# A change to a kernel

A Trainium2 kernel in Tile for eight cores. Each change is traced through the code before it is run; then its result is given, and at the end why.

## The inputs

From the reference program:

~~~python
D_MODEL = 2048
BATCH = 1
SEQ = 512
DEPTH = 1
CHUNK = 64
Q_BLOCK = 128
SB_HEADS = 8
SB_HEAD_DIM = 128
SB_WIDTH = SB_HEADS * SB_HEAD_DIM
SGU_GROUPS = 8
SGU_GROUP_DIM = 128
SGU_WIDTH = SGU_GROUPS * SGU_GROUP_DIM
SGU_LEN = 128
D_FF = 4 * D_MODEL
IN_COLS = 3 * SB_WIDTH + 2 * SGU_WIDTH + 2 * D_MODEL
EPS = 1e-6
kernel_name = "hybrid_stickbreak_sgu_block"
_drawn_inputs = setup_float32
def setup_float32(seed: int = 0) -> dict:
    key = jax.random.key(0)
    ks = jax.random.split(key, 16)
    f32 = jnp.float32
    nrm = lambda k, shape, s: jax.random.normal(k, shape, f32) * s
    return {
        "x": nrm(ks[0], (BATCH, SEQ, D_MODEL), 1.0),
        "g_mix": 1.0 + nrm(ks[1], (DEPTH, D_MODEL), 0.05),
        "w_in": nrm(ks[2], (DEPTH, D_MODEL, IN_COLS), D_MODEL ** -0.5),
        "g_q": 1.0 + nrm(ks[3], (DEPTH, SB_HEADS, SB_HEAD_DIM), 0.05),
        "g_k": 1.0 + nrm(ks[4], (DEPTH, SB_HEADS, SB_HEAD_DIM), 0.05),
        "sgu_ln_g": 1.0 + nrm(ks[5], (DEPTH, SGU_WIDTH), 0.05),
        "sgu_ln_b": nrm(ks[6], (DEPTH, SGU_WIDTH), 0.02),
        "w_spatial": nrm(ks[7], (DEPTH, SGU_GROUPS, SGU_LEN, SGU_LEN), SGU_LEN ** -0.5),
        "b_spatial": 1.0 + nrm(ks[8], (DEPTH, SGU_GROUPS, SGU_LEN), 0.05),
        "w_oa": nrm(ks[9], (DEPTH, SB_WIDTH, D_MODEL), SB_WIDTH ** -0.5),
        "w_ob": nrm(ks[10], (DEPTH, SGU_WIDTH, D_MODEL), SGU_WIDTH ** -0.5),
        "w_out": nrm(ks[11], (DEPTH, D_MODEL, D_MODEL), D_MODEL ** -0.5),
        "g_ff": 1.0 + nrm(ks[12], (DEPTH, D_MODEL), 0.05),
        "w_ff1": nrm(ks[13], (DEPTH, D_MODEL, D_FF), D_MODEL ** -0.5),
        "w_ff2": nrm(ks[14], (DEPTH, D_FF, D_MODEL), D_FF ** -0.5),
    }
def setup_float32(seed=0):
    import zlib
    import numpy as np
    out = dict(_drawn_inputs(seed))
    spreads = {}
    factors = {'g_q': 7.947, 'g_k': 7.617, 'sgu_ln_g': 3.799, 'sgu_ln_b': 8.0, 'b_spatial': 3.626}
    for name, (base, spread) in spreads.items():
        noise = np.random.default_rng([zlib.crc32(name.encode()), seed]).standard_normal(out[name].shape)
        drawn = base * np.exp(spread * noise) if base else spread * noise
        out[name] = __import__('jax').numpy.asarray(drawn.astype(out[name].dtype))
    for name, factor in factors.items():
        out[name] = (out[name] * factor).astype(out[name].dtype)
    return out
def setup_inputs():
    return {k: jnp.asarray(v).astype(jnp.bfloat16) for k, v in setup_float32(0).items()}
~~~

## The kernel

This version passes the check below.

~~~python
import concourse.bass as bass
from concourse import mybir
BF = mybir.dt.bfloat16
F32 = mybir.dt.float32
ALU = mybir.AluOpType
ACT = mybir.ActivationFunctionType
CORES = ("core_a", "core_b", "hbm")
GROUPS = [list(range(8))]
EPS = 1e-6
NEG = -30000.0
def input_shard_spec():
    return {
        "x": (None, None, CORES),
        "g_mix": (None, CORES),
        "g_q": (None, CORES, None),
        "g_k": (None, CORES, None),
        "sgu_ln_g": (None, CORES),
        "sgu_ln_b": (None, CORES),
        "w_spatial": (None, CORES, None, None),
        "b_spatial": (None, CORES, None),
        "w_oa": (None, None, CORES),
        "w_ob": (None, None, CORES),
        "w_out": (None, None, CORES),
        "g_ff": (None, CORES),
        "w_ff1": (None, None, CORES),
        "w_ff2": (None, None, CORES),
    }
def kernel(tc, ins, outs):
    nc = tc.nc
    PE, V, S, G, SP = nc.tensor, nc.vector, nc.scalar, nc.gpsimd, nc.sync
    out = outs[0]
    x = ins["x"]
    ET = mybir.EngineType
    DEP = mybir.DependencyInfo(mybir.DependencyClass.Sync, mybir.DependencyReason.DATA)
    with (
        tc.sbuf_pool(name="const", bufs=1) as cp,
        tc.sbuf_pool(name="acts", bufs=1) as ap_,
        tc.sbuf_pool(name="tmp", bufs=4) as tp,
        tc.psum_pool(name="mm", bufs=4) as mmp,
        tc.psum_pool(name="zz", bufs=2) as zzp,
        tc.psum_pool(name="sm", bufs=2) as smp,
        tc.manual_schedule(engines={ET.PE, ET.Activation, ET.DVE, ET.SP}),
    ):
        last = {}
        T = {}
        waiting = []
        def defer(n, fn):
            waiting.append([n, fn])
        def MM(*a, **k):
            last["pe"] = PE.matmul(*a, **k)
            for w in waiting:
                w[0] -= 1
            while waiting and waiting[0][0] <= 0:
                waiting.pop(0)[1]()
        def TR(*a):
            last["pe"] = PE.transpose(*a)
        def mm(dt=F32, shape=None):
            return mmp.tile(shape or [128, 512], dt, name="mm", tag="mm")
        def sm(shape, dt=F32):
            return smp.tile(shape, dt, name="sm", tag="sm")
        def A(i, shape, name):
            return ap_.tile(shape, BF, name=name, tag=f"A{i}")
        xo = ap_.tile([128, 4, 256], BF, name="xo")
        S.dma_start(out=xo[:], in_=x[0].rearrange("(t p) c -> p t c", p=128))
        pid = SP.partition_id()
        w_in = ins["w_in"]
        sp_loads = []
        def load_win(tile, c0, col, n):
            for kh in range(2):
                d = SP.dma_start(
                    out=tile[:, kh * 8:(kh + 1) * 8, c0:c0 + n],
                    in_=w_in[0, kh * 1024:(kh + 1) * 1024, bass.ds(pid * n + col, n)].rearrange("(k p) c -> p k c", p=128),
                )
                sp_loads.append(d)
        stag = cp.tile([128, 128], BF, name="stag")
        stag2 = cp.tile([128, 128], BF, name="stag2")
        zer = cp.tile([128, 512], BF, name="zer")
        V.memset(stag[:], 0.0)
        V.memset(zer[:], 0.0)
        S.dma_start(out=stag[0:2, :], in_=ins["g_mix"][0, :].rearrange("(k p) -> k p", p=128))
        S.preload_act_table_set("gelu_and_others")
        onesf = cp.tile([128, 128], F32, name="onesf")
        V.memset(onesf[:], 1.0)
        identf = cp.tile([128, 128], F32, name="identf")
        G.affine_select(out=identf[:], in_=onesf[:], compare_op=ALU.is_equal, fill=0.0, base=0, pattern=[[-1, 128]], channel_multiplier=1)
        ident = cp.tile([128, 128], BF, name="ident")
        V.tensor_copy(ident[:], identf[:])
        mhalf = cp.tile([128, 4], F32, name="mhalf")
        V.memset(mhalf[:], -0.5)
        V.memset(stag2[:], 0.0)
        w_ga = A(4, [128, 16, 256], "w_ga")
        w_vv = A(5, [128, 16, 256], "w_vv")
        w_qk = A(6, [128, 16, 256], "w_qk")
        w_gb = A(7, [128, 16, 256], "w_gb")
        w_u = ap_.tile([128, 16, 128], BF, name="w_u", tag="G0")
        load_win(w_ga, 0, 5120, 256)
        def load_rest(behind):
            first = len(sp_loads)
            load_win(w_qk, 0, 0, 128)
            load_win(w_qk, 128, 1024, 128)
            load_win(w_vv, 0, 2048, 128)
            load_win(w_vv, 128, 4096, 128)
            load_win(w_u, 0, 3072, 128)
            load_win(w_gb, 0, 7168, 256)
            tc.add_manual_dep(sp_loads[first].ins, behind.ins.name, DEP, reason="the x exchange goes first")
        wsp = cp.tile([128, 128], BF, name="wsp")
        rows = cp.tile([1, 1, 128], BF, name="rows")
        def load_small():
            G.dma_start(out=stag2[0:1, :], in_=ins["g_q"][0, :, :])
            G.dma_start(out=stag2[1:2, :], in_=ins["g_k"][0, :, :])
            G.dma_start(out=stag2[2:3, :], in_=ins["sgu_ln_g"][:, :])
            G.dma_start(out=stag2[3:5, :], in_=ins["g_ff"][0, :].rearrange("(k p) -> k p", p=128))
            G.dma_start(out=wsp[:], in_=ins["w_spatial"][0, 0, :, :])
            G.dma_start(out=stag2[5:6, :], in_=ins["sgu_ln_b"][:, :])
            G.dma_start(out=rows[:, 0, :], in_=ins["b_spatial"][0, :, :])
        w_ab = ap_.tile([128, 2, 8, 256], BF, name="w_ab", tag="w_ab")
        w_ob, w_oa = w_ab[:, 0], w_ab[:, 1]
        w1 = [ap_.tile([128, 16, 256], BF, name=f"w1_{i}") for i in range(4)]
        w2 = [ap_.tile([128, 8, 2, 256], BF, name="w2_0")]
        queue = []
        def later(dst, src):
            queue.append((dst, src))
        def halves(tile, src, n):
            r = src.rearrange("(k p) c -> p k c", p=128)
            for kh in range(2):
                later(tile[:, kh * n:(kh + 1) * n, :], r[:, kh * n:(kh + 1) * n, :])
        later(w_ob, ins["w_ob"][0].rearrange("(k p) c -> p k c", p=128))
        later(w_oa, ins["w_oa"][0].rearrange("(k p) c -> p k c", p=128))
        def later_wo():
            T["w_o"] = ap_.tile([128, 16, 256], BF, name="w_o", tag="w_o")
            halves(T["w_o"], ins["w_out"][0], 8)
        for i in range(4):
            halves(w1[i], ins["w_ff1"][0, :, i * 256:(i + 1) * 256], 8)
        def later_w2(i):
            for j in range(2):
                later(w2[i][:, :, j, :], ins["w_ff2"][0].rearrange("(r f j p) c -> p f j r c", r=8, f=4, j=2, p=128)[:, i, j])
        def pace(n=1):
            for _ in range(n):
                if queue:
                    dst, src = queue.pop(0)
                    d = SP.dma_start(out=dst, in_=src)
                    tc.add_manual_dep(d.ins, last["pe"].ins.name, DEP, reason="pace the weight loads")
        pc = cp.tile([128, 2], F32, name="pc")
        pc2 = cp.tile([128, 8], F32, name="pc2")
        gq = cp.tile([128, 1], F32, name="gq")
        trif = cp.tile([128, 128], F32, name="trif")
        tri = cp.tile([128, 128], BF, name="tri")
        mneg = cp.tile([128, 256], BF, name="mneg")
        nones = cp.tile([128, 128], BF, name="nones")
        epsc = cp.tile([128, 1], F32, name="epsc")
        nident = cp.tile([128, 128], BF, name="nident")
        onesm = cp.tile([128, 128], BF, name="onesm")
        gk, lng, gff, nlnb = pc2[:, 1:2], pc2[:, 2:3], pc2[:, 3:5], pc2[:, 6:7]
        G.affine_select(out=trif[:], in_=onesf[:], compare_op=ALU.is_ge, fill=0.0, base=0, pattern=[[-1, 128]], channel_multiplier=1)
        def warmup(warm, n):
            for _ in range(n):
                PE.matmul(warm[:], zer[:, 0:128], zer[:], start=True, stop=True)
        def first_consts():
            warm = zzp.tile([128, 512], F32, name="warm", tag="zz")
            warmup(warm, 4)
            ps = sm([128, 128], BF)
            TR(ps[:], stag[:], ident[:])
            V.tensor_copy(pc[:], ps[:, 0:2])
        def more_consts():
            V.tensor_scalar(tri[:], trif[:], -1.0, None, ALU.mult)
            V.memset(mneg[:, 128:256], 0.0)
            V.tensor_scalar(mneg[:, 0:128], trif[:], NEG, None, ALU.mult)
            V.memset(epsc[:], EPS)
            V.memset(onesm[:], 1.0 / 128.0)
        cur = {}
        def open_group(outs_, n):
            cur["cm"] = tc.collective(replica_groups=GROUPS, shared_outs=outs_, sems=n)
            cur["cc"] = cur["cm"].__enter__()
            cur["i"] = 0
        def close_group():
            cur["cm"].__exit__(None, None, None)
        def allgather(dst, src):
            cc, i = cur["cc"], cur["i"]
            cur["i"] += 1
            cc.remote_dma_broadcast_einops(dst, src, remote_sem=cc.sems[i], repeat="R p f -> S p R f")
            cc.wait_inc(cc.sems[i], 16, acquire=[dst])
        xT = [A(2 + h, [128, 2, 8, 2, 128], f"xT{h}") for h in range(2)]
        x_snd = ap_.tile([128, 4, 2, 128], BF, name="x_snd")
        ssq = cp.tile([128, 4], F32, name="ssq")
        ssq_all = cp.tile([128, 8, 4], F32, name="ssq_all")
        r = cp.tile([128, 4], F32, name="r")
        rT = cp.tile([128, 512], F32, name="rT")
        def xk(h, k):
            return xT[h][:, :, k // 2, k % 2, :]
        def prep(tb):
            pt = mm(BF, [128, 2, 128])
            for m in range(2):
                TR(pt[:, m, :], xo[:, tb, m * 128:(m + 1) * 128], ident[:])
            d = V.tensor_tensor(x_snd[:, tb], pt[:], pc[:].unsqueeze(2).to_broadcast([128, 2, 128]), ALU.mult)
            allgather(xT[tb // 2][:, tb % 2].rearrange("p r m t -> p r (m t)"), x_snd[:, tb].rearrange("p m t -> p (m t)"))
            jk = tp.tile([128, 256], BF, name="jk0", tag="jk", bufs=2)
            S.activation(jk[:], xo[:, tb, :], ACT.Square, accum_out=ssq[:, tb:tb + 1])
            return d
        def stat():
            V.tensor_reduce(r[:], ssq_all[:].rearrange("p r t -> p t r"), mybir.AxisListType.X, ALU.add)
            V.tensor_scalar(r[:], r[:], 1.0 / 2048.0, EPS, ALU.mult, ALU.add)
            G.tensor_tensor(r[:], r[:], mhalf[:], ALU.pow)
        rd = [cp.tile([128, 2, 2, 128], BF, name=f"rd{h}") for h in range(2)]
        def rdiag(h):
            for b in range(2):
                rc = r[:, 2 * h + b:2 * h + b + 1]
                S.mul(rd[h][:, 0, b], nident[:], rc)
                V.scalar_tensor_tensor(rd[h][:, 1, b], nident[:], rc, rd[h][:, 0, b], ALU.mult, ALU.subtract)
        def rbc(h):
            ps = sm([128, 256])
            for part in range(2):
                MM(ps[:], nones[:], rd[h][:, part].rearrange("p a b -> p (a b)"), start=(part == 0), stop=(part == 1))
            V.tensor_copy(rT[:, hs(h)], ps[:])
        def hs(h):
            return slice(h * 256, h * 256 + 256)
        def rTb(h):
            return rT[:, hs(h)].unsqueeze(1).to_broadcast([128, 2, 256])
        def proj(ps, w, h, m):
            for k in range(16):
                MM(ps, w[:, k, m * 128:(m + 1) * 128], xk(h, k), start=(k == 0), stop=(k == 15))
        tga = ap_.tile([128, 2, 2, 256], F32, name="tga")
        tgb = ap_.tile([128, 2, 2, 256], F32, name="tgb")
        def gate_evac(ps, tg, h):
            V.tensor_tensor(tg[:, h], ps[:], rTb(h), ALU.mult)
        def gate_tanh(tg, h):
            S.activation(tg[:, h], tg[:, h], ACT.Tanh, scale=0.5)
        v_sb = ap_.tile([128, 4, 128], BF, name="v_sb")
        vg = ap_.tile([128, 4, 128], F32, name="vg")
        st = cp.tile([128, 4, 2], F32, name="st")
        def vv(tb):
            ps = mm(F32, [128, 256])
            for k in range(16):
                MM(ps[:], xT[tb // 2][:, tb % 2, k // 2, k % 2, :], w_vv[:, k, :], start=(k == 0), stop=(k == 15))
            S.mul(vg[:, tb, :], ps[:, 128:256], r[:, tb:tb + 1])
            V.tensor_scalar(v_sb[:, tb, :], ps[:, 0:128], r[:, tb:tb + 1], None, ALU.mult)
        def vgelu():
            for tb in range(4):
                S.activation(vg[:, tb, :], vg[:, tb, :], ACT.Gelu, accum_out=st[:, tb, 0:1])
                jk = tp.tile([128, 128], F32, name="jk", tag="jk", bufs=2)
                V.scalar_tensor_tensor(jk[:], vg[:, tb, :], 1.0, vg[:, tb, :], ALU.mult, ALU.mult, accum_out=st[:, tb, 1:2])
        st_all = cp.tile([128, 8, 8], F32, name="st_all")
        st4 = cp.tile([128, 4, 8], F32, name="st4")
        mom = cp.tile([128, 4, 2], F32, name="mom")
        rstd = cp.tile([128, 4], F32, name="rstd")
        vn = ap_.tile([128, 4, 128], BF, name="vn")
        def ln_exchange():
            allgather(st_all[:], st[:].rearrange("p a b -> p (a b)"))
        def ln_stats():
            V.tensor_tensor(st4[:], st_all[:, 0:4, :], st_all[:, 4:8, :], ALU.add)
            V.tensor_tensor(st4[:, 0:2, :], st4[:, 0:2, :], st4[:, 2:4, :], ALU.add)
            V.tensor_tensor(mom[:].rearrange("p a b -> p (a b)"), st4[:, 0, :], st4[:, 1, :], ALU.add)
            V.tensor_scalar(mom[:], mom[:], 1.0 / 1024.0, None, ALU.mult)
            V.tensor_tensor(rstd[:], mom[:, :, 0], mom[:, :, 0], ALU.mult)
            V.tensor_tensor(rstd[:], mom[:, :, 1], rstd[:], ALU.subtract)
            V.tensor_scalar(rstd[:], rstd[:], 0.0, EPS, ALU.max, ALU.add)
            G.tensor_tensor(rstd[:], rstd[:], mhalf[:], ALU.pow)
        def ln_apply():
            for tb in range(4):
                V.tensor_scalar(vn[:, tb, :], vg[:, tb, :], mom[:, tb, 0:1], rstd[:, tb:tb + 1], ALU.subtract, ALU.mult)
        wT = cp.tile([128, 128], BF, name="wT")
        bias2 = cp.tile([128, 128], F32, name="bias2")
        def spatial_consts():
            ps = sm([128, 128], BF)
            TR(ps[:], stag2[:], ident[:])
            V.tensor_copy(pc2[:], ps[:, 0:8])
            V.tensor_scalar(gq[:], pc2[:, 0:1], 128.0 ** -0.5, None, ALU.mult)
            V.tensor_scalar(nlnb, pc2[:, 5:6], -1.0, None, ALU.mult)
        def spatial_consts1():
            ps = sm([128, 128], BF)
            TR(ps[:], wsp[:], ident[:])
            V.tensor_copy(wT[:], ps[:])
            V.memset(wT[64:128, 0:64], 0.0)
        nrow = cp.tile([128, 128], F32, name="nrow")
        def spatial_consts2():
            ps = sm([128, 2, 128])
            MM(ps[:, 0], nones[:], wT[:], start=True, stop=True)
            MM(ps[:, 1], nones[0:1, :], rows[:, 0, :], start=True, stop=True)
            V.tensor_scalar(nrow[:], ps[:, 1], -1.0, None, ALU.mult)
            V.scalar_tensor_tensor(bias2[:], ps[:, 0], nlnb, nrow[:], ALU.mult, ALU.add)
        qn = ap_.tile([128, 512], BF, name="qn")
        kn = ap_.tile([128, 512], BF, name="kn")
        qs = [None, None]
        sq = [None, None]
        def qk_evac(h, ps):
            qs[h] = tp.tile([128, 2, 256], F32, name="qs", tag="f2")
            V.tensor_tensor(qs[h][:], ps[:], rTb(h), ALU.mult)
            sq[h] = tp.tile([128, 512], BF, name="sq", tag="b1")
            S.activation(sq[h][:], qs[h][:].rearrange("p a b -> p (a b)"), ACT.Square)
        def qk_norm(h):
            ms = sm([128, 512])
            MM(ms[:], onesm[:], sq[h][:], start=True, stop=True)
            fac = tp.tile([128, 2, 256], F32, name="fac", tag="f2")
            facf = fac[:].rearrange("p a b -> p (a b)")
            S.activation(facf, ms[:], ACT.Ln, bias=epsc[:, 0:1])
            S.activation(facf, facf, ACT.Exp, scale=-0.5)
            V.scalar_tensor_tensor(qn[:, hs(h)], qs[h][:, 0, :], gq[:, 0:1], fac[:, 0, :], ALU.mult, ALU.mult)
            V.scalar_tensor_tensor(kn[:, hs(h)], qs[h][:, 1, :], gk, fac[:, 1, :], ALU.mult, ALU.mult)
        ug = ap_.tile([128, 512], F32, name="ug")
        def uproj(h):
            ps = mm(F32, [128, 256])
            proj(ps[:], w_u, h, 0)
            V.tensor_tensor(ug[:, hs(h)], ps[:], rT[:, hs(h)], ALU.mult)
        def ugelu():
            S.activation(ug[:], ug[:], ACT.Gelu)
        o_snd = ap_.tile([128, 2, 256], BF, name="o_snd")
        s_snd = ap_.tile([128, 512], BF, name="s_snd")
        def sgu():
            ps = sm([128, 4, 128])
            for b in range(4):
                MM(ps[:, b, :], vn[:, b, :], wT[:], start=True, stop=True)
            t1 = tp.tile([128, 4, 128], F32, name="t1", tag="f2")
            V.scalar_tensor_tensor(t1[:], ps[:], lng, bias2[:].unsqueeze(1).to_broadcast([128, 4, 128]), ALU.mult, ALU.add)
            for h in range(2):
                V.tensor_tensor(s_snd[:, hs(h)], t1[:, 2 * h:2 * h + 2].rearrange("p a b -> p (a b)"), ug[:, hs(h)], ALU.mult)
            for h in range(2):
                allgather(T["s_all"][:, h], s_snd[:, hs(h)])
        class Att:
            def __init__(self, h):
                self.h, self.nb = h, 2 * h + 2
                self.width = [512] * h + [384]
                self.hi, self.lo, self.at, self.z = [], [], [], []
                self.cols = []
                for sb in range(self.nb):
                    t0 = 128 if sb == self.nb - 1 else 0
                    self.cols.append((sb // 2, (sb % 2) * 256, 256 - t0, t0))
            def scores(self, p):
                h = self.h
                if h == 0:
                    zt = mm()
                else:
                    zt = zzp.tile([128, 512], F32, name="zz", tag="zz")
                self.z.append(zt)
                for sb in (2 * p, 2 * p + 1):
                    _, c0, n, t0 = self.cols[sb]
                    first = sb % 2 == 0
                    if sb >= 2 * h:
                        MM(zt[:, c0:c0 + n], ident[:], mneg[:, 0:n], start=first, stop=False, skip_group_check=True)
                        first = False
                    MM(zt[:, c0:c0 + n], kn[:, sb * 128:(sb + 1) * 128], qn[:, h * 256 + t0:h * 256 + 256], start=first, stop=True, skip_group_check=True)
            def soft(self):
                n = self.h + 1
                ms = []
                for p in range(n):
                    w, z = self.width[p], self.z[p]
                    m = tp.tile([128, 512], F32, name="att_m", tag="f2")
                    V.tensor_scalar(m[:, 0:w], z[:, 0:w], 30.0, None, ALU.min)
                    S.activation(m[:, 0:w], m[:, 0:w], ACT.Exp)
                    S.activation(m[:, 0:w], m[:, 0:w], ACT.Ln, bias=1.0)
                    ms.append(m)
                for p in range(n):
                    w, z, m = self.width[p], self.z[p], ms[p]
                    sp = tp.tile([128, 512], F32, name="att_sp", tag="f2")
                    V.tensor_tensor(sp[:, 0:w], m[:, 0:w], z[:, 0:w], ALU.max)
                    a = tp.tile([128, 512], BF, name="att_hi", tag="b1")
                    b = tp.tile([128, 512], BF, name="att_lo", tag="b1")
                    V.tensor_copy(a[:, 0:w], sp[:, 0:w])
                    V.tensor_tensor(b[:, 0:w], sp[:, 0:w], a[:, 0:w], ALU.subtract)
                    self.hi.append(a)
                    self.lo.append(b)
            def tails(self):
                nb, cols = self.nb, self.cols
                for sb in range(nb - 1, -1, -1):
                    p, c0, n, t0 = cols[sb]
                    zt = self.z[p]
                    MM(zt[:, c0:c0 + n], tri[:], self.hi[p][:, c0:c0 + n], start=False, stop=False, skip_group_check=True)
                    for s2 in range(sb + 1, nb):
                        p2, c2, n2, t2 = cols[s2]
                        d = t2 - t0
                        MM(zt[:, c0 + d:c0 + d + n2], nones[:], self.hi[p2][:, c2:c2 + n2], start=False, stop=False, skip_group_check=True)
                    MM(zt[:, c0:c0 + n], nident[:], self.lo[p][:, c0:c0 + n], start=False, stop=True, skip_group_check=True)
                    if sb % 2 == 0:
                        w = self.width[p]
                        a = tp.tile([128, 512], BF, name="att_a", tag="b1")
                        S.activation(a[:, 0:w], zt[:, 0:w], ACT.Exp)
                        self.at.insert(0, a)
            def values(self):
                h = self.h
                po = sm([128, 256])
                for sb, (p, c0, n, t0) in enumerate(self.cols):
                    MM(po[:, t0:256], v_sb[:, sb, :], self.at[p][:, c0:c0 + n], start=(sb == 0), stop=(sb == self.nb - 1))
                V.tensor_copy(o_snd[:, h, :], po[:])
                allgather(T["o_all"][:, h], o_snd[:, h, :])
        m_snd = ap_.tile([128, 2, 2, 256], BF, name="m_snd")
        m_all = [None, None]
        tas = [None, None]
        def merge_a(h):
            pa = mm(F32, [128, 2, 256])
            for m in range(2):
                for k in range(8):
                    MM(pa[:, m, :], w_oa[:, k, m * 128:(m + 1) * 128], T["o_all"][:, h, k, :], start=(k == 0), stop=(k == 7))
            tas[h] = tp.tile([128, 2, 256], F32, name="ma", tag="ta", bufs=2)
            V.scalar_tensor_tensor(tas[h][:], tga[:, h], 1.0, pa[:], ALU.add, ALU.mult)
        def merge_b(h):
            for m in range(2):
                pb = mm(F32, [128, 256])
                for k in range(8):
                    MM(pb[:], w_ob[:, k, m * 128:(m + 1) * 128], T["s_all"][:, h, k, :], start=(k == 0), stop=(k == 7))
                tb_ = tp.tile([128, 256], F32, name="mb", tag="f1", bufs=2)
                V.scalar_tensor_tensor(tb_[:], tgb[:, h, m, :], 1.0, pb[:], ALU.add, ALU.mult)
                V.tensor_tensor(m_snd[:, h, m, :], tb_[:], tas[h][:, m, :], ALU.add)
                allgather(m_all[h][:, m], m_snd[:, h, m, :])
        xn = ap_.tile([128, 4, 256], BF, name="xn")
        g_snd = ap_.tile([128, 4, 2, 128], BF, name="g_snd")
        g_all = [None, None]
        sx = cp.tile([128, 4], F32, name="sx")
        sx_all = cp.tile([128, 8, 4], F32, name="sx_all")
        rr2 = cp.tile([128, 4], F32, name="rr2")
        def wout(h):
            def send(b):
                tb = 2 * h + b
                pt = sm([128, 2, 128], BF)
                for m in range(2):
                    TR(pt[:, m, :], xn[:, tb, m * 128:(m + 1) * 128], ident[:])
                V.tensor_tensor(g_snd[:, tb], pt[:], gff.unsqueeze(2).to_broadcast([128, 2, 128]), ALU.mult)
                allgather(g_all[h][:, b], g_snd[:, tb].rearrange("p a b -> p (a b)"))
                if tb == 3:
                    allgather(sx_all[:], sx[:])
                    close_group()
            for b in range(2):
                tb = 2 * h + b
                ps = mm(F32, [128, 256])
                n = 0
                for m in range(2):
                    for rk in range(8):
                        MM(ps[:], m_all[h][:, m, rk, b * 128:(b + 1) * 128], T["w_o"][:, rk * 2 + m, :], start=(n == 0), stop=(n == 15))
                        n += 1
                V.scalar_tensor_tensor(xn[:, tb, :], ps[:], 0.5, xo[:, tb, :], ALU.mult, ALU.add)
                jk = tp.tile([128, 256], BF, name="jk2", tag="jk", bufs=2)
                S.activation(jk[:], xn[:, tb, :], ACT.Square, accum_out=sx[:, tb:tb + 1])
                defer(8, lambda b=b: send(b))
        def ff_scale():
            V.tensor_reduce(rr2[:], sx_all[:].rearrange("p r t -> p t r"), mybir.AxisListType.X, ALU.add)
            V.tensor_scalar(rr2[:], rr2[:], 1.0 / 2048.0, EPS, ALU.mult, ALU.add)
            V.reciprocal(rr2[:], rr2[:])
        act_tag = [[2, 3, 4, 5], [6, 7, 0, 1]]
        act_all = [None, None]
        def ff1(h):
            for fp in range(4):
                ps = mm(F32, [128, 2, 2, 128])
                for j in range(2):
                    for k in range(16):
                        MM(ps[:, j], w1[fp][:, k, j * 128:(j + 1) * 128],
                           g_all[h][:, :, k // 2, (k % 2) * 128:(k % 2) * 128 + 128], start=(k == 0), stop=(k == 15))
                if h == 0 and fp == 0:
                    for hh in range(2):
                        act_all[hh] = [A(act_tag[hh][f], [128, 8, 512], f"act{hh}{f}") for f in range(4)]
                    open_group([a[:] for hh in range(2) for a in act_all[hh]], 8)
                a = tp.tile([128, 512], BF, name="ft", tag="ft", bufs=3)
                pf = ps[:].rearrange("p a b c -> p (a b c)")
                rl = tp.tile([128, 512], F32, name="rl", tag="f2")
                S.activation(rl[:], pf, ACT.Relu)
                V.tensor_tensor(a[:], rl[:], pf, ALU.mult)
                allgather(act_all[h][fp][:], a[:])
                yield fp
        y_snd = ap_.tile([128, 4, 256], BF, name="y_snd")
        def ff2(tb):
            h, b = tb // 2, tb % 2
            if tb == 0:
                for hh in range(2):
                    full[hh] = ap_.tile([128, 2, 2048], BF, name=f"full{hh}", tag=("G0", "o_all")[hh])
                open_group([f[:] for f in full], 8)
            f = full[h][:, b, :].rearrange("p (r c) -> p r c", r=8)
            o = out[0, tb * 128:(tb + 1) * 128, :].rearrange("p (r c) -> p r c", r=8)
            for c0, c1 in (((0, 256),) if tb < 3 else ((0, 64), (64, 128), (128, 192), (192, 224), (224, 256))):
                ps = mm(F32, [128, c1 - c0])
                n = 0
                for fp in range(4):
                    for rk in range(8):
                        for j in range(2):
                            MM(ps[:], act_all[h][fp][:, rk, j * 256 + b * 128:j * 256 + b * 128 + 128], w2[fp][:, rk, j, c0:c1], start=(n == 0), stop=(n == 63))
                            n += 1
                V.scalar_tensor_tensor(y_snd[:, tb, c0:c1], ps[:], rr2[:, tb:tb + 1], xn[:, tb, c0:c1], ALU.mult, ALU.add)
                for p0, p1 in ((0, 128),):
                    allgather(f[p0:p1, :, c0:c1], y_snd[p0:p1, tb, c0:c1])
                    SP.dma_start(out=o[p0:p1, :, c0:c1], in_=f[p0:p1, :, c0:c1])
        full = [None, None]
        T["o_all"] = ap_.tile([128, 2, 8, 256], BF, name="o_all", tag="o_all")
        T["s_all"] = ap_.tile([128, 2, 8, 256], BF, name="s_all", tag="s_all")
        open_group([xT[0][:], xT[1][:], ssq_all[:]], 5)
        first_consts()
        for tb in range(4):
            d = prep(tb)
        allgather(ssq_all[:], ssq[:])
        close_group()
        load_rest(d)
        load_small()
        warmup(zzp.tile([128, 512], F32, name="warm2", tag="zz"), 5)
        V.memset(nones[:], -1.0)
        V.tensor_scalar(nident[:], identf[:], -1.0, None, ALU.mult)
        more_consts()
        stat()
        rdiag(0)
        rdiag(1)
        pg = [mm(F32, [128, 2, 256]) for _ in range(2)]
        for tb in range(4):
            h, b = tb // 2, tb % 2
            for m in range(2):
                for k in range(16):
                    MM(pg[h][:, m, b * 128:(b + 1) * 128], w_ga[:, k, m * 128:(m + 1) * 128], xT[h][:, b, k // 2, k % 2, :], start=(k == 0), stop=(k == 15))
        def evac(h):
            rbc(h)
            gate_evac(pg[h], tga, h)
            gate_tanh(tga, h)
        ps = mm(F32, [128, 2, 256])
        ps2 = mm(F32, [128, 2, 256])
        defer(4, lambda: evac(0))
        defer(12, lambda: evac(1))
        proj(ps[:, 0, :], w_qk, 0, 0)
        proj(ps2[:, 0, :], w_qk, 1, 0)
        S.preload_act_table_set("natural_log_exp_and_others")
        for h in range(2):
            m_all[h] = A(h, [128, 2, 8, 256], f"m_all{h}")
        open_group([T["o_all"][:], T["s_all"][:], st_all[:], m_all[0][:], m_all[1][:]], 9)
        defer(4, spatial_consts)
        defer(10, spatial_consts1)
        proj(ps[:, 1, :], w_qk, 0, 1)
        qk_evac(0, ps)
        defer(12, lambda: qk_norm(0))
        spatial_consts2()
        later_wo()
        proj(ps2[:, 1, :], w_qk, 1, 1)
        pace(2)
        qk_evac(1, ps2)
        att = [Att(0), Att(1)]
        att[0].scores(0)
        att[0].soft()
        defer(12, lambda: qk_norm(1))
        vv(0)
        pace(2)
        vv(1)
        pace(2)
        att[0].tails()
        att[1].scores(0)
        att[1].scores(1)
        att[1].soft()
        vv(2)
        pace(2)
        att[0].values()
        vv(3)
        pace(2)
        defer(8, att[1].tails)
        uproj(0)
        S.preload_act_table_set("gelu_and_others")
        vgelu()
        ln_exchange()
        uproj(1)
        ugelu()
        att[1].values()
        ps = mm(F32, [128, 2, 256])
        proj(ps[:, 0, :], w_gb, 0, 0)
        ln_stats()
        proj(ps[:, 1, :], w_gb, 0, 1)
        pace(2)
        gate_evac(ps, tgb, 0)
        gate_tanh(tgb, 0)
        ln_apply()
        ps = mm(F32, [128, 2, 256])
        defer(10, sgu)
        proj(ps[:, 0, :], w_gb, 1, 0)
        proj(ps[:, 1, :], w_gb, 1, 1)
        gate_evac(ps, tgb, 1)
        gate_tanh(tgb, 1)
        merge_a(0)
        merge_b(0)
        merge_a(1)
        for h in range(2):
            g_all[h] = ap_.tile([128, 2, 8, 256], BF, name=f"g_all{h}", tag=("G0", "o_all")[h])
        merge_b(1)
        close_group()
        open_group([g_all[0][:], g_all[1][:], sx_all[:]], 5)
        wout(0)
        wout(1)
        w2.append(ap_.tile([128, 8, 2, 256], BF, name="w2_1", tag="w_ab"))
        w2.append(ap_.tile([128, 8, 2, 256], BF, name="w2_2", tag="s_all"))
        w2.append(ap_.tile([128, 8, 2, 256], BF, name="w2_3", tag="w_o"))
        for i in range(4):
            later_w2(i)
        for h in range(2):
            for fp in ff1(h):
                if h == 0:
                    pace(2)
        close_group()
        assert not queue, len(queue)
        ff_scale()
        for tb in range(4):
            ff2(tb)
        close_group()
~~~

## The check

Each version is built for the chip and then run in the instruction-level simulator with its race detector on. The run must end, and the outputs must be finite and agree with the reference within bounds. A version can fail by a data race, a semaphore race, a deadlock, NaN or inf, wrong values, a read of memory that it has not written, or a refusal by the build. The simulator fills memory that was never written with NaN and refuses most reads of bytes that still belong to an earlier tile. Tile gives a tile its slot at its first write; tiles of one tag take their slots in the order in which the code first writes them, while other ready work may be reordered; a deadlock over slots is found when the kernel is built.

## Change 1, to the kernel above

~~~diff
--- before.py
+++ after.py
@@ -156,8 +156,6 @@
             for _ in range(n):
                 PE.matmul(warm[:], zer[:, 0:128], zer[:], start=True, stop=True)
         def first_consts():
-            warm = zzp.tile([128, 512], F32, name="warm", tag="zz")
-            warmup(warm, 4)
             ps = sm([128, 128], BF)
             TR(ps[:], stag[:], ident[:])
             V.tensor_copy(pc[:], ps[:, 0:2])
@@ -179,20 +177,25 @@
             cur["i"] += 1
             cc.remote_dma_broadcast_einops(dst, src, remote_sem=cc.sems[i], repeat="R p f -> S p R f")
             cc.wait_inc(cc.sems[i], 16, acquire=[dst])
-        xT = [A(2 + h, [128, 2, 8, 2, 128], f"xT{h}") for h in range(2)]
-        x_snd = ap_.tile([128, 4, 2, 128], BF, name="x_snd")
+        xT = [A(2, [128, 2, 8, 2, 128], "xT0"), A(3, [128, 8, 2, 2, 128], "xT1")]
+        x_snd = ap_.tile([128, 4, 2, 128], BF, name="x_snd", tag="xsnd")
         ssq = cp.tile([128, 4], F32, name="ssq")
         ssq_all = cp.tile([128, 8, 4], F32, name="ssq_all")
         r = cp.tile([128, 4], F32, name="r")
         rT = cp.tile([128, 512], F32, name="rT")
         def xk(h, k):
-            return xT[h][:, :, k // 2, k % 2, :]
+            return xT[0][:, :, k // 2, k % 2, :] if h == 0 else xT[1][:, k // 2, :, k % 2, :]
+        def xkt(tb, k):
+            return xT[0][:, tb, k // 2, k % 2, :] if tb < 2 else xT[1][:, k // 2, tb - 2, k % 2, :]
         def prep(tb):
             pt = mm(BF, [128, 2, 128])
             for m in range(2):
                 TR(pt[:, m, :], xo[:, tb, m * 128:(m + 1) * 128], ident[:])
             d = V.tensor_tensor(x_snd[:, tb], pt[:], pc[:].unsqueeze(2).to_broadcast([128, 2, 128]), ALU.mult)
-            allgather(xT[tb // 2][:, tb % 2].rearrange("p r m t -> p r (m t)"), x_snd[:, tb].rearrange("p m t -> p (m t)"))
+            if tb < 2:
+                allgather(xT[0][:, tb].rearrange("p r m t -> p r (m t)"), x_snd[:, tb].rearrange("p m t -> p (m t)"))
+            elif tb == 3:
+                allgather(xT[1][:].rearrange("p r b m t -> p r (b m t)"), x_snd[:, 2:4].rearrange("p b m t -> p (b m t)"))
             jk = tp.tile([128, 256], BF, name="jk0", tag="jk", bufs=2)
             S.activation(jk[:], xo[:, tb, :], ACT.Square, accum_out=ssq[:, tb:tb + 1])
             return d
@@ -230,7 +233,7 @@
         def vv(tb):
             ps = mm(F32, [128, 256])
             for k in range(16):
-                MM(ps[:], xT[tb // 2][:, tb % 2, k // 2, k % 2, :], w_vv[:, k, :], start=(k == 0), stop=(k == 15))
+                MM(ps[:], xkt(tb, k), w_vv[:, k, :], start=(k == 0), stop=(k == 15))
             S.mul(vg[:, tb, :], ps[:, 128:256], r[:, tb:tb + 1])
             V.tensor_scalar(v_sb[:, tb, :], ps[:, 0:128], r[:, tb:tb + 1], None, ALU.mult)
         def vgelu():
@@ -284,7 +287,7 @@
         def qk_evac(h, ps):
             qs[h] = tp.tile([128, 2, 256], F32, name="qs", tag="f2")
             V.tensor_tensor(qs[h][:], ps[:], rTb(h), ALU.mult)
-            sq[h] = tp.tile([128, 512], BF, name="sq", tag="b1")
+            sq[h] = tp.tile([128, 512], BF, name="sq", tag="b1", bufs=6)
             S.activation(sq[h][:], qs[h][:].rearrange("p a b -> p (a b)"), ACT.Square)
         def qk_norm(h):
             ms = sm([128, 512])
@@ -351,8 +354,8 @@
                     w, z, m = self.width[p], self.z[p], ms[p]
                     sp = tp.tile([128, 512], F32, name="att_sp", tag="f2")
                     V.tensor_tensor(sp[:, 0:w], m[:, 0:w], z[:, 0:w], ALU.max)
-                    a = tp.tile([128, 512], BF, name="att_hi", tag="b1")
-                    b = tp.tile([128, 512], BF, name="att_lo", tag="b1")
+                    a = tp.tile([128, 512], BF, name="att_hi", tag="b1", bufs=6)
+                    b = tp.tile([128, 512], BF, name="att_lo", tag="b1", bufs=6)
                     V.tensor_copy(a[:, 0:w], sp[:, 0:w])
                     V.tensor_tensor(b[:, 0:w], sp[:, 0:w], a[:, 0:w], ALU.subtract)
                     self.hi.append(a)
@@ -370,7 +373,7 @@
                     MM(zt[:, c0:c0 + n], nident[:], self.lo[p][:, c0:c0 + n], start=False, stop=True, skip_group_check=True)
                     if sb % 2 == 0:
                         w = self.width[p]
-                        a = tp.tile([128, 512], BF, name="att_a", tag="b1")
+                        a = tp.tile([128, 512], BF, name="att_a", tag="at", bufs=2)
                         S.activation(a[:, 0:w], zt[:, 0:w], ACT.Exp)
                         self.at.insert(0, a)
             def values(self):
@@ -382,14 +385,12 @@
                 allgather(T["o_all"][:, h], o_snd[:, h, :])
         m_snd = ap_.tile([128, 2, 2, 256], BF, name="m_snd")
         m_all = [None, None]
-        tas = [None, None]
         def merge_a(h):
             pa = mm(F32, [128, 2, 256])
             for m in range(2):
                 for k in range(8):
                     MM(pa[:, m, :], w_oa[:, k, m * 128:(m + 1) * 128], T["o_all"][:, h, k, :], start=(k == 0), stop=(k == 7))
-            tas[h] = tp.tile([128, 2, 256], F32, name="ma", tag="ta", bufs=2)
-            V.scalar_tensor_tensor(tas[h][:], tga[:, h], 1.0, pa[:], ALU.add, ALU.mult)
+            V.scalar_tensor_tensor(tga[:, h], tga[:, h], 1.0, pa[:], ALU.add, ALU.mult)
         def merge_b(h):
             for m in range(2):
                 pb = mm(F32, [128, 256])
@@ -397,10 +398,9 @@
                     MM(pb[:], w_ob[:, k, m * 128:(m + 1) * 128], T["s_all"][:, h, k, :], start=(k == 0), stop=(k == 7))
                 tb_ = tp.tile([128, 256], F32, name="mb", tag="f1", bufs=2)
                 V.scalar_tensor_tensor(tb_[:], tgb[:, h, m, :], 1.0, pb[:], ALU.add, ALU.mult)
-                V.tensor_tensor(m_snd[:, h, m, :], tb_[:], tas[h][:, m, :], ALU.add)
+                V.tensor_tensor(m_snd[:, h, m, :], tb_[:], tga[:, h, m, :], ALU.add)
                 allgather(m_all[h][:, m], m_snd[:, h, m, :])
         xn = ap_.tile([128, 4, 256], BF, name="xn")
-        g_snd = ap_.tile([128, 4, 2, 128], BF, name="g_snd")
         g_all = [None, None]
         sx = cp.tile([128, 4], F32, name="sx")
         sx_all = cp.tile([128, 8, 4], F32, name="sx_all")
@@ -411,8 +411,8 @@
                 pt = sm([128, 2, 128], BF)
                 for m in range(2):
                     TR(pt[:, m, :], xn[:, tb, m * 128:(m + 1) * 128], ident[:])
-                V.tensor_tensor(g_snd[:, tb], pt[:], gff.unsqueeze(2).to_broadcast([128, 2, 128]), ALU.mult)
-                allgather(g_all[h][:, b], g_snd[:, tb].rearrange("p a b -> p (a b)"))
+                V.tensor_tensor(T["g_snd"][:, tb], pt[:], gff.unsqueeze(2).to_broadcast([128, 2, 128]), ALU.mult)
+                allgather(g_all[h][:, b], T["g_snd"][:, tb].rearrange("p a b -> p (a b)"))
                 if tb == 3:
                     allgather(sx_all[:], sx[:])
                     close_group()
@@ -476,7 +476,7 @@
         full = [None, None]
         T["o_all"] = ap_.tile([128, 2, 8, 256], BF, name="o_all", tag="o_all")
         T["s_all"] = ap_.tile([128, 2, 8, 256], BF, name="s_all", tag="s_all")
-        open_group([xT[0][:], xT[1][:], ssq_all[:]], 5)
+        open_group([xT[0][:], xT[1][:], ssq_all[:]], 4)
         first_consts()
         for tb in range(4):
             d = prep(tb)
@@ -484,7 +484,7 @@
         close_group()
         load_rest(d)
         load_small()
-        warmup(zzp.tile([128, 512], F32, name="warm2", tag="zz"), 5)
+        warmup(zzp.tile([128, 512], F32, name="warm", tag="zz"), 7)
         V.memset(nones[:], -1.0)
         V.tensor_scalar(nident[:], identf[:], -1.0, None, ALU.mult)
         more_consts()
@@ -496,7 +496,7 @@
             h, b = tb // 2, tb % 2
             for m in range(2):
                 for k in range(16):
-                    MM(pg[h][:, m, b * 128:(b + 1) * 128], w_ga[:, k, m * 128:(m + 1) * 128], xT[h][:, b, k // 2, k % 2, :], start=(k == 0), stop=(k == 15))
+                    MM(pg[h][:, m, b * 128:(b + 1) * 128], w_ga[:, k, m * 128:(m + 1) * 128], xkt(tb, k), start=(k == 0), stop=(k == 15))
         def evac(h):
             rbc(h)
             gate_evac(pg[h], tga, h)
@@ -522,20 +522,20 @@
         pace(2)
         qk_evac(1, ps2)
         att = [Att(0), Att(1)]
-        att[0].scores(0)
-        att[0].soft()
         defer(12, lambda: qk_norm(1))
         vv(0)
         pace(2)
+        att[0].scores(0)
+        att[0].soft()
         vv(1)
         pace(2)
-        att[0].tails()
         att[1].scores(0)
         att[1].scores(1)
         att[1].soft()
         vv(2)
         pace(2)
-        att[0].values()
+        att[0].tails()
+        defer(8, att[0].values)
         vv(3)
         pace(2)
         defer(8, att[1].tails)
@@ -568,6 +568,7 @@
         merge_b(1)
         close_group()
         open_group([g_all[0][:], g_all[1][:], sx_all[:]], 5)
+        T["g_snd"] = ap_.tile([128, 4, 2, 128], BF, name="g_snd", tag="xsnd")
         wout(0)
         wout(1)
         w2.append(ap_.tile([128, 8, 2, 256], BF, name="w2_1", tag="w_ab"))
~~~

### Trace

1. The hunks in order.
 - `first_consts` loses its `warm` tile (tag `zz`) and four matmuls.
 - `xT[1]` becomes [128, 8, 2, 2, 128] (p r b m t) under tag A3. `x_snd` gets tag `xsnd`. `xk` is rewritten and `xkt` is new.
 - `prep` sends blocks 0 and 1 singly, and blocks 2 and 3 in one broadcast at tb 3.
 - `vv` reads `xkt`.
 - Tag `b1` goes from 4 to 6 slots for `sq`, `att_hi` and `att_lo`. `att_a` moves to tag `at` with 2.
 - `merge_a` writes into `tga` in place of a `ta` tile, and `merge_b` reads `tga`.
 - `g_snd` is now made later, under `xsnd`, through `T["g_snd"]`.
 - The first group asks for 4 semaphores instead of 5.
 - The second warmup goes from 5 to 7 matmuls.
 - The `w_ga` loop uses `xkt`.
 - `att[0]`'s scores and soft move after `vv(0)`, its tails after `vv(2)`, and its values into a defer of 8 inside `vv(3)`.

2. Removed warmup. The block held no wait; it only wrote a `zz` tile that nothing reads. `TR(ps[:], stag[:], ident[:])` sets `last["pe"]` itself, and `zer` is still zeroed by `V.memset(zer[:], 0.0)` before the later warmup. Tag `zz` now sees warm, z0, z1 in 2 slots. The third tile needs only the warm matmuls complete, and they are earlier on PE. Closed.

3. Layout of `xT[1]`. The destination `rearrange("p r b m t -> p r (b m t)")` is [128, 8, 512], and the source `x_snd[:, 2:4]` flattens to [128, 512], ordered b, m, t. Rank r's element (b, m, t) therefore lands at `xT[1][:, r, b, m, t]`. Feature block k belongs to rank k//2, half k%2. `xk(1, 0)` is `xT[1][:, 0, :, 0, :]`, shape [128, 2, 128]; `xk(1, 7)` is rank 3, half 1; `xk(1, 15)` is rank 7, half 1. Tokens run as b then t, so the 256 columns match `ps`. `xkt(3, 15)` is `[:, 7, 1, 1, :]`, token block 3. The tb < 2 form equals the old one. Both layouts hold 8192 bytes per partition, so tag A3 does not grow.

4. Could the joint broadcast read block 2 or 3 before it is written? The tb 2 `V.tensor_tensor` writes `x_snd[:, 2]`; at tb 3 the write of `x_snd[:, 3]` precedes the `allgather` call. The broadcast names both as its source, so Tile makes it wait for both. `d` is still the tb 3 instruction, so `load_rest(d)` keeps its edge.

5. Semaphores of the first group. The calls are tb 0 (index 0), tb 1 (1), tb 3 (2) and `ssq_all` (3): four uses of `sems=4`, each with its own `wait_inc(..., 16, acquire=[dst])`. Nothing is shared or left over. In the third group values(0), `st_all`, values(1), two `s_all` and four `m_all` still make nine.

6. Tag `f2`, four slots. When does `qk_norm(0)` fire? Its count of 12 loses 2 in `spatial_consts2` and 10 in `proj(ps2[:, 1, :], ...)`, so `fac0` follows `qs0` before `qs1`. `qk_norm(1)` fires at the twelfth matmul of `vv(0)`. First writes are qs0, fac0, qs1, fac1, then att0's m and sp, then att1's m, m, sp, sp. Att0's m and sp replace qs0 and fac0, already consumed. Att1's two m tiles replace qs1 and fac1, consumed by the `qn` and `kn` writes; its two sp tiles replace att0's m and sp, whose last readers precede in V order. No wait points forward.

7. Tag `b1`. The order is sq0, sq1, att0 hi, lo, att1 hi0, lo0, hi1, lo1. The question is whether att1's soft, now before `att[0].tails()`, needs a slot that only those tails free. With 6 slots, hi0 and lo0 take the fifth and sixth; hi1 and lo1 take sq0 and sq1, read last by the `ms` matmuls of the two `qk_norm` calls, both earlier on PE. Four slots would have closed a cycle here; six do not. Every `b1` call carries `bufs=6`.

8. Tag `at`. The first tile is att0's, from `att[0].tails()`. `att[0].values` fires after 8 matmuls of `vv(3)`. `att[1].tails` fires after 8 matmuls of `uproj(0)`: it writes p = 1 in the free slot, then p = 0 in att0's slot, whose reader is earlier on PE. `att[1].values()` comes after `uproj(1)`, with both tiles live. The Exp calls sit before the gelu table preload.

9. Tag `mm`, four banks. After pg0, pg1, ps, ps2 come vv0, att0's z, vv1, vv2, vv3, `uproj(0)`. The z bank stays held across `vv(1)` and `vv(2)`; vv0, z, vv1 and vv2 fill the four. `vv(3)` takes vv0's, freed by its ACT and V readers, and z ends at the Exp in tails, before `vv(3)`. Z accumulates with `start=False` after other groups ran, but those were in other banks; the Trainium skill, on PSUM, says a `first_mm` clears bits only in its own bank and quadrants, so z's bits survive.

10. Data order for attention. `att[0].scores` needs the half 0 columns of `kn` and `qn`, from `qk_norm(0)`; `att[1].scores` needs half 1, written during `vv(0)`. `att[0].values` reads `v_sb` blocks 0 and 1, written by `vv(0)` and `vv(1)`. Tag `sm`: its `po` follows tiles already evacuated.

11. In-place `tga`. The output and first input are the same fp32 SBUF pattern and `pa` is the single PSUM tensor, which VectorE may read. The skill's overlap hazard belongs to 2-port modes and partial overlap; a PSUM input rules those modes out and the overlap is exact. `tga[:, h, m, :]` matches the [h, m, 256] layout, and each half is updated once, after its Tanh.

12. `xsnd` reuse. `T["g_snd"]` is set before `wout(0)`, and `send` looks it up when it runs. Its first write waits for the release of `x_snd`, whose last readers are the x broadcasts; those do not depend on anything later. All four blocks are written before each is sent.

13. Space: `b1` adds 2 KiB and `at` 2 KiB; `ta` frees 4 KiB and `g_snd` 2 KiB. The total falls. The `pace` calls and the queue order are unchanged in number, so the `assert not queue` still holds.

14. No fault was followed to an end. The riskiest access is att1's write of `hi1` and `lo1` before att0's tails, closed by `tag="b1", bufs=6` with the two `sq` tiles already read. The forecast is a pass.

Verdict before the run: it passes the check (chance of passing: 90 in 100).

### Result

The version passed the check.

## Why change 1 passed

A near version deadlocked:

~~~text
concourse.bass_interp.DeadlockException: Deadlock detected!
Tile att_a_642 (needed by I-643, InstActivation from kernel.py::377) is waiting for a slot of tag 'b1' of pool 'tmp' (bufs=4); all of that tag's slots are held by att_hi_606, att_hi_612, att_lo_607, att_lo_613.
If the tiles on a line above must be live at the same time, raise bufs= for their tag or give some of them another tag.
Core 0, ins I-654, InstMatmult from kernel.py::50 deadlocked waiting for instruction I-643, InstActivation from kernel.py::377 to complete in instruction I-654
[cut]
~~~

From that version to this one (the hunks that bear on the fault; 6 others are left out):

~~~diff
--- before.py
+++ after.py
@@ -288,5 +288,5 @@
             qs[h] = tp.tile([128, 2, 256], F32, name="qs", tag="f2")
             V.tensor_tensor(qs[h][:], ps[:], rTb(h), ALU.mult)
-            sq[h] = tp.tile([128, 512], BF, name="sq", tag="b1")
+            sq[h] = tp.tile([128, 512], BF, name="sq", tag="b1", bufs=6)
             S.activation(sq[h][:], qs[h][:].rearrange("p a b -> p (a b)"), ACT.Square)
         def qk_norm(h):
@@ -355,6 +355,6 @@
                     sp = tp.tile([128, 512], F32, name="att_sp", tag="f2")
                     V.tensor_tensor(sp[:, 0:w], m[:, 0:w], z[:, 0:w], ALU.max)
-                    a = tp.tile([128, 512], BF, name="att_hi", tag="b1")
-                    b = tp.tile([128, 512], BF, name="att_lo", tag="b1")
+                    a = tp.tile([128, 512], BF, name="att_hi", tag="b1", bufs=6)
+                    b = tp.tile([128, 512], BF, name="att_lo", tag="b1", bufs=6)
                     V.tensor_copy(a[:, 0:w], sp[:, 0:w])
                     V.tensor_tensor(b[:, 0:w], sp[:, 0:w], a[:, 0:w], ALU.subtract)
@@ -374,5 +374,5 @@
                     if sb % 2 == 0:
                         w = self.width[p]
-                        a = tp.tile([128, 512], BF, name="att_a", tag="b1")
+                        a = tp.tile([128, 512], BF, name="att_a", tag="at", bufs=2)
                         S.activation(a[:, 0:w], zt[:, 0:w], ACT.Exp)
                         self.at.insert(0, a)
~~~

The easiest place to break is the slot for `att_a` in `att[0].tails()`, now called after `att[1].soft()`. In the near version, `sq`, `att_hi`, `att_lo` and `att_a` all share `b1` with 4 slots. Order: sq0, sq1, att0's hi and lo, att1's hi0 and lo0 (the sq slots), hi1 and lo1 (the slots that att0's tail matmuls release), then `att_a_642`.

The message lists `att_hi_606`, `att_lo_607`, `att_hi_612`, `att_lo_613` as holders; counting ids along the code makes them both pairs of att1. Only `att[1].tails` frees them. It stands on PE behind the matmuls of `att[0].values`, and those wait for the Exp, I-643, that writes `att_a_642`. By the same count I-654 is the first of these matmuls (likely). That is the cycle.

Here `att_a` has `tag="at", bufs=2`, so its first tile takes an empty slot. With `bufs=6` on `b1`, hi1 and lo1 reuse the sq slots, whose `ms` matmuls come earlier on PE. The code suggests that the `at` edit alone would break the cycle, and so would `bufs=6` on every `b1` call, that of `att_a` included (not run).

The rule comes from the message: a tile waits until a slot of its tag is free. The starting kernel called `att[0].tails()` before `att[1].soft()`, which protected its four slots.

On a chip. No chip run of this version is shown, and a pass in the simulator leaves that open.

The trace in hindsight. The forecast was right. Steps 7 and 8 decided it: step 7 by the slot order, step 8 by the separate `at` slots.

Step 7, "Four slots would have closed a cycle here", is false. "Here" is the write of hi1 and lo1, and the message shows `att_hi_612` and `att_lo_613` holding slots. Their write waits only for att0's tails, which PE can run. The cycle closes at `att_a_642`.

Step 14, "closed by `tag="b1", bufs=6`", names hi1 and lo1 as the riskiest write; the run puts it at `att_a`.

Step 5, "In the third group values(0)", is false: that group of nine is the second opened.

Step 12, "All four blocks are written before each is sent", holds only block by block: `send` writes one block of `g_snd` and broadcasts it before the next block is written.

The pass settles, for the simulator, the joint broadcast, the `xsnd` reuse and the in-place `tga`.

To carry over. When a reordering lets a later block's tiles of a tag be written before an earlier block's last tile of that tag, list first writes against slots and check that the last tile's slot is not freed only by work queued behind its own reader.
